# A change to a kernel

A Trainium2 kernel in Tile for eight cores. Each change is traced through the code before it is run; then its result is given, and at the end why.

## The inputs

From the reference program:

~~~python
D_MODEL = 1024
BATCH = 1
SEQ = 2048
DEPTH = 1
N_HEADS = 16
HEAD_DIM = D_MODEL // N_HEADS
N_MIXERS = 2
CHUNK = 64
LEFT_CHUNKS = 8
BAND = (LEFT_CHUNKS + 1) * CHUNK
REL_CLIP = 128
N_REL = (CHUNK - 1) + REL_CLIP + 1
Q_BLOCK = 128
D_FF = int(math.ceil(D_MODEL * 8 / 3 / 256) * 256)
N_A_LAYERS = (DEPTH + N_MIXERS - 1) // N_MIXERS
RMS_EPS = 1e-6
kernel_name = "hybrid_chunkattn_stickbreak_trunk"
_drawn_inputs = setup_float32
def setup_float32(seed: int = 0) -> dict:
    key = jax.random.key(0)
    ks = jax.random.split(key, 12)
    d, f = D_MODEL, D_FF
    nrm = lambda k, shape, fan: jax.random.normal(k, shape, jnp.float32) * (fan ** -0.5)
    gain = lambda k: 1.0 + 0.02 * jax.random.normal(k, (DEPTH, d), jnp.float32)
    return {
        "x": jax.random.normal(ks[0], (BATCH, SEQ, d), jnp.float32),
        "g_pre_mix": gain(ks[1]),
        "g_post_mix": gain(ks[2]),
        "w_qkv": nrm(ks[3], (DEPTH, d, 3 * d), d),
        "w_o": nrm(ks[4], (DEPTH, d, d), d),
        "rel_bias": 0.5 * jax.random.normal(ks[5], (N_A_LAYERS, N_HEADS, N_REL), jnp.float32),
        "g_pre_ffn": gain(ks[6]),
        "g_post_ffn": gain(ks[7]),
        "w_gate": nrm(ks[8], (DEPTH, d, f), d),
        "w_up": nrm(ks[9], (DEPTH, d, f), d),
        "w_down": nrm(ks[10], (DEPTH, f, d), f),
    }
def setup_float32(seed=0):
    import zlib
    import numpy as np
    out = dict(_drawn_inputs(seed))
    spreads = {}
    factors = {'g_post_mix': 3.414, 'g_pre_ffn': 3.305, 'g_post_ffn': 4.957}
    for name, (base, spread) in spreads.items():
        noise = np.random.default_rng([zlib.crc32(name.encode()), seed]).standard_normal(out[name].shape)
        drawn = base * np.exp(spread * noise) if base else spread * noise
        out[name] = __import__('jax').numpy.asarray(drawn.astype(out[name].dtype))
    for name, factor in factors.items():
        out[name] = (out[name] * factor).astype(out[name].dtype)
    return out
def setup_inputs():
    return {k: jnp.asarray(v).astype(jnp.bfloat16) for k, v in setup_float32(0).items()}
~~~

## The kernel

This version passes the check below.

~~~python
import numpy as np
import concourse.bass as bass
import concourse.tile as tile
from concourse import mybir
from concourse.libnrt import (
    PhysicalAddress,
    get_dma_mask_from_physical,
    logical_to_physical_core_id,
)
BF = mybir.dt.bfloat16
F32 = mybir.dt.float32
ACT = mybir.ActivationFunctionType
ALU = mybir.AluOpType
EPS = 1e-6
H = 16
FF = 2816
NF = 22
FORCE = 0
def input_shard_spec():
    return {"x": (None, ("core_a", "core_b", "hbm"), None)}
def _peer(arm, r):
    lg = arm.logical - arm.logical % 8 + r
    me = logical_to_physical_core_id(arm.logical, arm.node_id_4, trn_type="TRN2")
    phys = logical_to_physical_core_id(lg, arm.node_id_4, trn_type="TRN2")
    pa = PhysicalAddress.from_phys(phys)
    return dict(
        pid=pa.pnc,
        routing_id=pa.rid,
        dma_engine_mask=get_dma_mask_from_physical(me, phys),
    )
def _inc(arm, src):
    lg = arm.logical - arm.logical % 8 + src
    me = logical_to_physical_core_id(arm.logical, arm.node_id_4, trn_type="TRN2")
    phys = logical_to_physical_core_id(lg, arm.node_id_4, trn_type="TRN2")
    return bin(get_dma_mask_from_physical(phys, me)).count("1")
def kernel(tc, ins, outs):
    nc = tc.nc
    out = outs[0]
    x_d, wqkv_d, wo_d = ins["x"], ins["w_qkv"], ins["w_o"]
    GROUPS = [list(range(8))]
    POOL, SP = mybir.EngineType.Pool, mybir.EngineType.SP
    from contextlib import ExitStack
    es = ExitStack()
    with es:
        sb = es.enter_context(tc.sbuf_pool(name="sb", bufs=1))
        dr = es.enter_context(
            tc.tile_pool(name="dr", bufs=1, space=bass.MemoryType.DRAM)
        )
        ps = es.enter_context(tc.psum_pool(name="ps", bufs=1))
        def T(name, shape, dtype, offset):
            return sb.tile(shape, dtype, name=name, offset=offset)
        WK, WV, WQ, WO, GA, UP, REST = 0, 16384, 32768, 49152, 65536, 110592, 155648
        cur = [REST]
        def R(name, shape, dtype):
            n = int(np.prod(shape[1:])) * (2 if dtype == BF else 4)
            o = cur[0]
            cur[0] += (n + 31) // 32 * 32
            t = T(name, shape, dtype, o)
            return t
        wk = T("wk", [128, 8, 1024], BF, WK)
        wv = T("wv", [128, 8, 1024], BF, WV)
        wq = T("wq", [128, 8, 1024], BF, WQ)
        wo = T("wo", [128, 8, 1024], BF, WO)
        x_sb = R("x_sb", [128, 2, 1024], BF)
        act0_off = cur[0]
        cur[0] += 5632
        hT = T("hT", [128, 8, 256], BF, act0_off)
        x2 = [x_sb[:, i, :] for i in range(2)]
        gpm = R("gpm", [128, 1024], BF)
        qbd_off = cur[0]
        qbd = R("qbd", [128, 2, 8, 2, 128], BF)
        kt_own = R("kt_own", [128, 8, 256], BF)
        kt_halo = R("kt_halo", [128, 2, 8, 256], BF)
        v_own = R("v_own", [128, 2, H, 65], BF)
        v_halo = R("v_halo", [128, 2, 2, H, 65], BF)
        eb_off = cur[0]
        eb = R("eb", [128, H, 2, 128], BF)
        ident = R("ident", [128, 128], BF)
        anti = R("anti", [128, 128], BF)
        gT = R("gT", [128, 16], F32)
        stat = R("stat", [128, 72], F32)
        mhalf = R("mhalf", [128, 1], F32)
        cnt = R("cnt", [128, 6], F32)
        flag = R("flag", [1, 1], mybir.dt.int32)
        b191 = R("b191", [128, H], BF)
        pass
        def after(inst, *others):
            for o in others:
                tc.add_manual_dep(
                    inst.ins, o.ins.name,
                    mybir.DependencyInfo(mybir.DependencyClass.Sync, mybir.DependencyReason.DATA),
                    reason="bound the loads in flight",
                )
        stream = []
        def load(dst, src, ahead=2, behind=None):
            d = nc.sync.dma_start(out=dst, in_=src)
            if behind is None and len(stream) >= ahead:
                behind = stream[-ahead]
            if behind is not None:
                after(d, behind)
            stream.append(d)
            return d
        rb = T("rb", [H, 192], BF, GA)
        ext = T("ext", [H, 384], BF, GA + 512)
        nb = T("nb", [H, 1], F32, GA + 2048)
        graw = T("graw", [16, 128], BF, GA + 4096)
        x_v = x_d[0].rearrange("(t p) c -> p t c", p=128)
        wqkv_v = wqkv_d[0].rearrange("(k p) c -> p k c", p=128)
        nc.sync.dma_start(out=x_sb[:, 0, :], in_=x_v[:, 0, :])
        nc.scalar.dma_start(out=x_sb[:, 1, :], in_=x_v[:, 1, :])
        nc.sync.dma_start(
            out=graw[0:8, :], in_=ins["g_pre_mix"][0].rearrange("(a b) -> a b", b=128)
        )
        nc.scalar.dma_start(
            out=graw[8:16, :], in_=ins["g_pre_ffn"][0].rearrange("(a b) -> a b", b=128)
        )
        for k0 in range(0, 8, 2):
            load(wk[:, k0 : k0 + 2, :], wqkv_v[:, k0 : k0 + 2, 1024:2048], 99)
        nc.gpsimd.dma_start(out=rb[:], in_=ins["rel_bias"][0])
        warm = T("warm", [128, 128], BF, UP + 4096)
        nc.vector.memset(warm[:], 0.0)
        nc.vector.memset(mhalf[:], -0.5)
        nc.gpsimd.memset(ext[:], 1.0)
        wps = ps.tile([128, 128], F32, name="wps", tag="acc", bufs=3)
        for _ in range(48):
            nc.tensor.matmul(wps[:], lhsT=warm[:], rhs=warm[:], start=True, stop=True)
        nc.gpsimd.memset(anti[:], 0.0)
        nc.gpsimd.affine_select(
            out=anti[:], in_=anti[:], compare_op=ALU.not_equal, fill=1.0, base=-127,
            pattern=[[1, 128]], channel_multiplier=1,
        )
        nc.gpsimd.memset(ident[:], 0.0)
        nc.gpsimd.affine_select(
            out=ident[:], in_=ident[:], compare_op=ALU.not_equal, fill=1.0, base=0,
            pattern=[[-1, 128]], channel_multiplier=1,
        )
        nstat = [0]
        rstd_last = []
        def st_col():
            c = nstat[0]
            nstat[0] += 1
            return stat[:, c : c + 1]
        def rstd_of(last, first=None):
            r, e = st_col(), st_col()
            if first is None:
                nc.gpsimd.tensor_scalar(e, last, EPS, None, ALU.add)
            else:
                f = st_col()
                nc.gpsimd.tensor_scalar(f, first, EPS, None, ALU.add)
                nc.gpsimd.tensor_tensor(e, last, f, ALU.add)
            rstd_last[:] = [nc.gpsimd.tensor_tensor(r, e, mhalf[:], ALU.pow)]
            return r
        sq = [T(f"sq{t}", [128, 1024], BF, UP + 2048 * t) for t in range(2)]
        dg = [T(f"dg{t}", [128, 128], F32, UP + 4608 + 512 * t) for t in range(2)]
        ones = T("ones", [128, 128], F32, UP + 5632)
        nc.vector.memset(ones[:], 1.0)
        rs = []
        for t in range(2):
            ms = st_col()
            if t == 0:
                nc.scalar.activation(sq[t][:], x_sb[:, t, :], ACT.Square, scale=1.0 / 32, accum_out=ms)
            else:
                nc.vector.scalar_tensor_tensor(
                    sq[t][:], x_sb[:, t, :], 1.0 / 1024, x_sb[:, t, :], ALU.mult, ALU.mult, accum_out=ms
                )
            rs.append(rstd_of(ms))
        nc.vector.tensor_scalar(nb[:], rb[:, 191:192], -1.0, None, ALU.mult)
        nc.scalar.activation(ext[:, 64:256], rb[:], ACT.Exp, bias=nb[:], scale=1.0)
        nc.gpsimd.tensor_copy(ext[:, 0:64], ext[:, 64:65].to_broadcast([H, 64]))
        ext_d = dr.tile([H, 384], BF, name="ext_d")
        nc.gpsimd.dma_start(out=ext_d[:], in_=ext[:])
        nc.gpsimd.memset(cnt[:], 0.0)
        gap = T("gap", [H, 192], F32, GA + 8192)
        junk = T("junk", [H, 192], F32, GA + 9216)
        nc.vector.tensor_scalar(gap[:], rb[:], nb[:], None, ALU.add)
        def count(v, lo, hi, c):
            o = junk if v.shape[0] == H else junkl
            nc.vector.scalar_tensor_tensor(o[:], v, lo, v, ALU.max, ALU.is_equal, accum_out=cnt[0 : v.shape[0], c : c + 1])
            nc.vector.scalar_tensor_tensor(o[:], v, hi, v, ALU.min, ALU.is_equal, accum_out=cnt[0 : v.shape[0], c + 1 : c + 2])
        count(gap[:], -40.0, 40.0, 4)
        one = st_col()
        nc.gpsimd.memset(one, 1.0)
        gps = ps.tile([128, 512], F32, name="gps", tag="o", bufs=2)
        nc.tensor.matmul(gps[:, 0:16], lhsT=graw[:], rhs=ident[0:16, 0:16], start=True, stop=True)
        nc.vector.tensor_copy(gT[:], gps[:, 0:16])
        for t in range(2):
            for k0 in (0, 4):
                tp = ps.tile([128, 4, 128], F32, name="tp", tag="st", bufs=3)
                for k in range(4):
                    nc.tensor.matmul(
                        tp[:, k, :], lhsT=x_sb[:, t, (k0 + k) * 128 : (k0 + k + 1) * 128],
                        rhs=anti[:], start=True, stop=True,
                    )
                if k0:
                    for k in range(4):
                        nc.scalar.activation(
                            hT[:, 4 + k, t * 128 : (t + 1) * 128], tp[:, k], ACT.Copy,
                            scale=gT[:, 4 + k : 5 + k],
                        )
                else:
                    nc.vector.tensor_tensor(
                        hT[:, k0 : k0 + 4, t * 128 : (t + 1) * 128], tp[:],
                        gT[:, k0 : k0 + 4].unsqueeze(2).to_broadcast([128, 4, 128]), ALU.mult,
                    )
        for k0 in (0, 4):
            load(wv[:, k0 : k0 + 4, :], wqkv_v[:, k0 : k0 + 4, 2048:3072], behind=stream[1])
        exd = ext_d[:]
        for h0 in (0, 8):
            load(
                eb[:, h0 : h0 + 8],
                bass.AP(exd.tensor, exd.offset + 384 * h0, [[1, 128], [384, 8], [1, 256]]),
                99,
            )
        load(wq[:, :, 0:512], wqkv_v[:, :, 0:512], 99)
        load(wq[:, :, 512:1024], wqkv_v[:, :, 512:1024], behind=stream[5])
        after(nc.gpsimd.memset(v_halo[:], 0.0), rstd_last[0])
        nc.vector.memset(kt_halo[:], 0.0)
        nc.gpsimd.memset(v_own[:, :, :, 64:65], 1.0)
        nc.gpsimd.memset(qbd[:], 0.0)
        kacc = [
            ps.tile([128, 2, 256], F32, name="kacc", tag="acc" if j < 3 else "st", bufs=3) for j in range(4)
        ]
        for k0 in range(0, 8, 2):
            for dt in range(8):
                for k in range(k0, k0 + 2):
                    nc.tensor.matmul(
                        kacc[dt // 2][:, dt % 2, :], lhsT=wk[:, k, dt * 128 : (dt + 1) * 128],
                        rhs=hT[:, k, :], start=(k == 0 and dt % 2 == 0), stop=(k == 7), skip_group_check=True,
                    )
        rps = ps.tile([128, 512], F32, name="rps", tag="o", bufs=2)
        rcol = R("rcol", [128, 2], F32)
        rbc = R("rbc", [128, 256], F32)
        for t in range(2):
            nc.vector.tensor_scalar(dg[t][:], anti[:], rs[t], None, ALU.mult)
            nc.tensor.matmul(rps[:, t * 128 : (t + 1) * 128], lhsT=ones[:], rhs=dg[t][:], start=True, stop=True)
            nc.tensor.matmul(rps[:, 256 + t : 257 + t], lhsT=dg[t][:], rhs=ones[:, 0:1], start=True, stop=True)
        nc.vector.tensor_copy(rbc[:], rps[:, 0:256])
        nc.vector.tensor_copy(rcol[:], rps[:, 256:258])
        for j in range(4):
            nc.vector.tensor_tensor(
                kt_own[:, 2 * j : 2 * j + 2, :], kacc[j][:], rbc[:].unsqueeze(1).to_broadcast([128, 2, 256]), ALU.mult
            )
        vacc = {}
        for i, (t, n) in enumerate(((0, 0), (0, 1), (1, 0), (1, 1))):
            vacc[t, n] = ps.tile([128, 512], F32, name="va", tag="st" if i < 2 else "acc", bufs=3)
        for k0 in (0, 4):
            for t, n in ((0, 0), (0, 1), (1, 0), (1, 1)):
                for k in range(k0, k0 + 4):
                    nc.tensor.matmul(
                        vacc[t, n][:], lhsT=hT[:, k, t * 128 : (t + 1) * 128],
                        rhs=wv[:, k, n * 512 : (n + 1) * 512], start=(k == 0), stop=(k == 7),
                    )
        for t, n in ((0, 0), (0, 1), (1, 0), (1, 1)):
            nc.scalar.activation(
                v_own[:, t, n * 8 : (n + 1) * 8, 0:64], vacc[t, n][:].rearrange("p (h d) -> p h d", d=64),
                ACT.Copy, scale=rcol[:, t : t + 1],
            )
        wg = T("wg", [128, 8, FF], BF, GA)
        wu = T("wu", [128, 8, FF], BF, UP)
        wo_v = wo_d[0].rearrange("(k p) c -> p k c", p=128)
        for k0 in (0, 4):
            load(wo[:, k0 : k0 + 4], wo_v[:, k0 : k0 + 4], 1 if k0 == 0 else 2)
        load(gpm[:], ins["g_post_mix"][0].partition_broadcast(128))
        g_v = ins["w_gate"][0].rearrange("(k p) c -> p k c", p=128)
        u_v = ins["w_up"][0].rearrange("(k p) c -> p k c", p=128)
        for c0 in range(0, FF, 352):
            load(wg[:, :, c0 : c0 + 352], g_v[:, :, c0 : c0 + 352])
            load(wu[:, :, c0 : c0 + 352], u_v[:, :, c0 : c0 + 352])
        pieces = []
        for a in (0, 4):
            pieces.append((kt_own[:, a : a + 4, :], kt_halo, lambda d, a=a: kt_halo[:, d, a : a + 4, :]))
        for t in range(2):
            pieces.append((v_own[:, t], v_halo, lambda d, t=t: v_halo[:, d, t]))
        with tc.collective(
            replica_groups=GROUPS, shared_outs=[kt_halo[:], v_halo[:]], sems=4, alternate_barrier_sems=True
        ) as cc:
            for arm in tc.SwitchCoreId([POOL], n=256):
                rank = arm.logical % 8
                if rank == 7:
                    cc.wait_entry_barrier(synchronizes=[kt_halo[:], v_halo[:]])
                for i, (own, _, slot) in enumerate(pieces):
                    for d in (1, 2):
                        if rank + d < 8:
                            cc.remote_dma(
                                slot(2 - d), own, remote_sem=cc.sems[i], **_peer(arm, rank + d),
                            )
                for i, (_, _, slot) in enumerate(pieces):
                    inc = sum(_inc(arm, rank - d) for d in (1, 2) if rank - d >= 0)
                    if inc:
                        cc.wait_inc(
                            cc.sems[i], inc, acquire=[slot(0), slot(1)], expected_ns=(5000, 5000, 7000, 7000)[i]
                        )
        PB = [T(f"P{j}", [128, 5, 2, 128], BF, WV + 2560 * j if j < 6 else WK + 2560 * (j - 6)) for j in range(10)]
        On = T("On", [128, 1024], BF, WK + 10240)
        OT = T("OT", [128, 8, 128], BF, WK + 12288)
        mg = T("mg", [128, 1024], BF, WK + 14336)
        linv = [R(f"linv{i}", [128, H], F32) for i in range(2)]
        th = [R(f"th{j}", [128, 2, 128], F32) for j in range(2)]
        junkl = R("junkl", [128, H], BF)
        assert cur[0] <= 212863 and nstat[0] <= 72, cur[0]
        def q_proj(m):
            qa = ps.tile([128, 512], F32, name="qa", tag="acc", bufs=3)
            for k in range(8):
                nc.tensor.matmul(
                    qa[:, 0:256], lhsT=wq[:, k, m * 128 : (m + 1) * 128], rhs=hT[:, k, :],
                    start=(k == 0), stop=(k == 7),
                )
            qv = qa[:, 0:256].rearrange("p (t q) -> p t q", q=128)[:, :, ::-1]
            rv = rbc[:].rearrange("p (t q) -> p t q", q=128)[:, :, ::-1]
            for a in range(2):
                sl = slice(64 * a, 64 * a + 64)
                nc.vector.scalar_tensor_tensor(qbd[sl, :, m, a, :], qv[sl], 0.125, rv[sl], ALU.mult, ALU.mult)
        def kt_tile(i, m):
            if i < 4:
                return kt_halo[:, i // 2, m, (i % 2) * 128 : (i % 2 + 1) * 128]
            return kt_own[:, m, (i - 4) * 128 : (i - 3) * 128]
        def v_tile(i, h):
            if i < 4:
                return v_halo[:, i // 2, i % 2, h, :]
            return v_own[:, i - 4, h, :]
        npb = [0]
        pbuf = {}
        def scores(qt, m):
            P = pbuf[qt, m] = PB[npb[0] % 10]
            npb[0] += 1
            for lo, n in ((3, 2), (1, 2), (0, 1)):
                s = ps.tile([128, 2, 2, 128], F32, name="s", tag="st", bufs=3)
                for j in range(n):
                    nc.tensor.matmul(
                        s[:, j], lhsT=kt_tile(qt + lo + j, m), rhs=qbd[:, qt, m], start=True, stop=True,
                    )
                nc.scalar.activation(P[:, lo : lo + n], s[:, 0:n], ACT.Exp)
            ebv = eb[:, 2 * m : 2 * m + 2, ::-1, :].rearrange("p h t q -> p t h q")
            nc.vector.tensor_tensor(P[:, 3:5], P[:, 3:5], ebv, ALU.mult)
            nc.gpsimd.memset(P[64:128, 0, :, 64:128], 0.0)
        ops = {}
        def pv(qt, m):
            P = pbuf[qt, m]
            if m % 2 == 0:
                ops[qt] = ps.tile([128, 4, 65], F32, name="o", tag="o", bufs=2)
            o = ops[qt]
            for a in range(2):
                for i, t in enumerate((3, 4, 1, 2, 0)):
                    nc.tensor.matmul(
                        o[:, 2 * (m % 2) + a, :], lhsT=P[:, t, a, :], rhs=v_tile(qt + t, 2 * m + a),
                        start=(i == 0), stop=(i == 4),
                    )
            if m % 2:
                g = m // 2
                lv = linv[qt][:, 4 * g : 4 * g + 4]
                nc.vector.reciprocal(lv, o[:, :, 64:65].rearrange("p h o -> p (h o)"))
                nc.vector.tensor_tensor(
                    On[:, g * 256 : (g + 1) * 256].rearrange("p (h d) -> p h d", d=64),
                    o[:, :, 0:64], lv.unsqueeze(2).to_broadcast([128, 4, 64]), ALU.mult,
                )
        def out_proj(qt, On, OT, mg):
            for half in range(2):
                tp = ps.tile([128, 4, 128], BF, name="tpo", tag="acc", bufs=3)
                for k in range(4):
                    nc.tensor.transpose(tp[:, k, :], On[:, (4 * half + k) * 128 : (4 * half + k + 1) * 128], ident[:])
                nc.vector.tensor_copy(OT[:, 4 * half : 4 * half + 4], tp[:])
            parts = []
            for n in range(2):
                ma = ps.tile([128, 512], F32, name="ma", tag="acc", bufs=3)
                for k in range(8):
                    nc.tensor.matmul(
                        ma[:], lhsT=OT[:, k, :], rhs=wo[:, k, n * 512 : (n + 1) * 512],
                        start=(k == 0), stop=(k == 7),
                    )
                c = st_col()
                sl = slice(n * 512, (n + 1) * 512)
                nc.scalar.activation(h2[:, sl], ma[:], ACT.Square, scale=1.0 / 32, accum_out=c)
                nc.vector.tensor_tensor(mg[:, sl], ma[:], gpm[:, sl], ALU.mult)
                parts.append(c)
            r = rstd_of(parts[1], parts[0])
            nc.vector.scalar_tensor_tensor(x2[qt], mg, r, x_sb[:, qt, :], ALU.mult, ALU.add)
            c = st_col()
            nc.scalar.activation(h2[:], x2[qt], ACT.Square, scale=1.0 / 32, accum_out=c)
            r2 = rstd_of(c)
            nc.vector.tensor_scalar(h2[:], x2[qt], r2, None, ALU.mult)
        def ffn_in(qt):
            for half in range(2):
                tp2 = ps.tile([128, 4, 128], BF, name="tp2", tag="acc", bufs=3)
                for k in range(4):
                    nc.tensor.transpose(tp2[:, k, :], h2[:, (4 * half + k) * 128 : (4 * half + k + 1) * 128], ident[:])
                nc.vector.tensor_tensor(
                    h2T[qt][:, 4 * half : 4 * half + 4], tp2[:],
                    gT[:, 8 + 4 * half : 12 + 4 * half].unsqueeze(2).to_broadcast([128, 4, 128]), ALU.mult,
                )
        nth = [0]
        def ffn_up(rt, j):
            a = ps.tile([128, 2, 2, 128], F32, name="gu", tag="acc", bufs=3)
            for gi, w in enumerate((wg, wu)):
                for c in range(2):
                    f = 2 * j + c
                    for k in range(8):
                        nc.tensor.matmul(
                            a[:, gi, c, :], lhsT=w[:, k, f * 128 : (f + 1) * 128], rhs=h2T[rt][:, k, :],
                            start=(k == 0), stop=(k == 7),
                        )
            t = th[nth[0] % 2]
            nth[0] += 1
            nc.scalar.activation(t[:], a[:, 0], ACT.Tanh, scale=0.5)
            nc.vector.scalar_tensor_tensor(t[:], t[:], 1.0, a[:, 0], ALU.add, ALU.mult)
            nc.vector.scalar_tensor_tensor(
                act[rt][:, 2 * j : 2 * j + 2, :], t[:], 0.5, a[:, 1], ALU.mult, ALU.mult
            )
        def with_true_max():
            for t in range(2):
                nc.sync.dma_start(out=x_sb[:, t, :], in_=x_v[:, t, :])
            a0 = act[0][:].rearrange("p a b -> p (a b)")
            a1 = act[1][:].rearrange("p a b -> p (a b)")
            fon = [a0[:, 0:1024], a0[:, 1024:2048]]
            P = a0[:, 2048:2688]
            PT = a1[:, 2048:2688].rearrange("p (t q) -> p t q", q=128)
            tab = a1[:, 0:2048].rearrange("p (h t k) -> p h t k", h=8, t=2)
            frb, fext = a0[0:H, 2048:2240], a0[0:H, 2240:2624]
            rbd = ins["rel_bias"][0]
            nc.sync.dma_start(out=frb, in_=rbd)
            nc.sync.dma_start(
                out=b191[:], in_=bass.AP(rbd.tensor, rbd.offset + 191, [[0, 128], [192, H]]),
                allow_slow_non_contiguous=True,
            )
            nc.vector.tensor_copy(fext[:, 64:256], frb)
            nc.vector.tensor_copy(fext[:, 0:64], frb[:, 0:1].to_broadcast([H, 64]))
            nc.vector.tensor_copy(fext[:, 256:384], frb[:, 191:192].to_broadcast([H, 128]))
            fext_d = dr.tile([H, 384], BF, name="fext_d")
            nc.sync.dma_start(out=fext_d[:], in_=fext)
            fd = fext_d[:]
            far = stat[:, nstat[0] : nstat[0] + H]
            nstat[0] += H
            nc.vector.tensor_copy(far, b191[:])
            absent = []
            for slot in range(2):
                c = st_col()
                nc.vector.tensor_scalar(c, v_halo[:, slot, 0, 0, 64:65], -1.0, 3e38, ALU.add, ALU.mult)
                absent.append(c)
            here = st_col()
            nc.vector.memset(here, 0.0)
            ma, mb = st_col(), st_col()
            for g in range(2):
                nc.sync.dma_start(
                    out=tab, in_=bass.AP(fd.tensor, fd.offset + 384 * 8 * g, [[1, 128], [384, 8], [1, 256]])
                )
                for qt in range(2):
                    for hh in range(8):
                        h = 8 * g + hh
                        m, a = h // 2, h % 2
                        sa = ps.tile([128, 4, 128], F32, name="sa", tag="st", bufs=3)
                        sc = ps.tile([128, 4, 128], F32, name="sc", tag="st", bufs=3)
                        for t in range(5):
                            s_t = sa[:, t] if t < 4 else sc[:, 0]
                            nc.tensor.matmul(
                                s_t, lhsT=qbd[:, qt, m, a, :], rhs=kt_tile(qt + t, m), start=True, stop=True
                            )
                        for t in range(5):
                            s_t = sa[:, t] if t < 4 else sc[:, 0]
                            mk = absent[(qt + t) // 2] if qt + t < 4 else here
                            if t < 3:
                                nc.vector.tensor_scalar(s_t, s_t, far[:, h : h + 1], mk, ALU.add, ALU.add)
                            else:
                                nc.vector.scalar_tensor_tensor(s_t, s_t, mk, tab[:, hh, 4 - t], ALU.add, ALU.add)
                        nc.vector.memset(sa[64:128, 0, 64:128], -3e38)
                        nc.vector.memset(sc[0:64, 0, 0:64], -3e38)
                        nc.vector.tensor_reduce(ma, sa[:].rearrange("p t k -> p (t k)"), mybir.AxisListType.X, ALU.max)
                        nc.vector.tensor_reduce(mb, sc[:, 0], mybir.AxisListType.X, ALU.max)
                        nc.vector.tensor_scalar(ma, ma, mb, -1.0, ALU.max, ALU.mult)
                        nc.scalar.activation(P[:, 0:512], sa[:].rearrange("p t k -> p (t k)"), ACT.Exp, bias=ma)
                        nc.scalar.activation(P[:, 512:640], sc[:, 0], ACT.Exp, bias=ma)
                        pt = ps.tile([128, 8, 128], BF, name="pt", tag="acc", bufs=3)
                        for t in range(5):
                            nc.tensor.transpose(pt[:, t], P[:, t * 128 : (t + 1) * 128], ident[:])
                        nc.vector.tensor_copy(PT, pt[:, 0:5])
                        o = ps.tile([128, 4, 65], F32, name="fo", tag="acc", bufs=3)
                        for t in range(5):
                            nc.tensor.matmul(
                                o[:, 0], lhsT=PT[:, t], rhs=v_tile(qt + t, h), start=(t == 0), stop=(t == 4)
                            )
                        lv = linv[qt][:, h : h + 1]
                        nc.vector.reciprocal(lv, o[:, 0, 64:65])
                        nc.vector.tensor_scalar(fon[qt][:, h * 64 : h * 64 + 64], o[:, 0, 0:64], lv, None, ALU.mult)
            for qt in range(2):
                out_proj(
                    qt, fon[qt], a1[:, 0:1024].rearrange("p (k q) -> p k q", q=128), a1[:, 1024:2048]
                )
                ffn_in(qt)
            for qt in range(2):
                for j in range(NF // 2):
                    ffn_up(qt, j)
        def wdt(f):
            return (wd_k[:, f] if f < 8 else wd_v[:, f - 8] if f < 16 else wd_q[:, f - 16])
        order = list(range(16, NF)) + list(range(8, 16)) + list(range(8))
        def down_mms(rt, n, ya):
            for i, f in enumerate(order):
                nc.tensor.matmul(
                    ya[:], lhsT=act[rt][:, f, :], rhs=wdt(f)[:, n * 512 : (n + 1) * 512],
                    start=(i == 0), stop=(i == NF - 1),
                )
        def ffn_down(rt, ya_done=None):
            parts = []
            for n in range(2):
                sl = slice(n * 512, (n + 1) * 512)
                if n == 0 and ya_done is not None:
                    ya = ya_done
                else:
                    ya = ps.tile([128, 512], F32, name="ya", tag="acc", bufs=3)
                    down_mms(rt, n, ya)
                c = st_col()
                nc.scalar.activation(junk3[:, sl], ya[:], ACT.Square, scale=1.0 / 32, accum_out=c)
                nc.vector.tensor_tensor(yg[:, sl], ya[:], gpf[:, sl], ALU.mult)
                parts.append(c)
            r = rstd_of(parts[1], parts[0])
            for n in range(2):
                sl = slice(n * 512, (n + 1) * 512)
                nc.vector.scalar_tensor_tensor(oo[rt][:, sl], yg[:, sl], r, x2[rt][:, sl], ALU.mult, ALU.add)
        def gather(rt):
            out_v = out[0].rearrange("(r t p) c -> p r t c", t=2, p=128)
            with tc.collective(
                replica_groups=GROUPS, shared_outs=[recv[rt][:]], sems=14, alternate_barrier_sems=True
            ) as cc:
                for arm in tc.SwitchCoreId([POOL, SP, mybir.EngineType.Activation], n=256):
                    rank = arm.logical % 8
                    if rank:
                        for n in range(2):
                            cc.remote_dma(
                                recv[rt][:, rank - 1, n], oo[rt][:, n * 512 : (n + 1) * 512],
                                remote_sem=cc.sems[2 * rank - 2 + n], **_peer(arm, 0),
                            )
                    else:
                        cc.wait_entry_barrier(synchronizes=[recv[rt][:]])
                        nc.sync.dma_start(out=out_v[:, 0, rt], in_=oo[rt][:])
                        for n in range(2):
                            for i, s in enumerate((6, 7, 4, 1, 5, 2, 3)):
                                cc.wait_inc(cc.sems[2 * s - 2 + n], _inc(arm, s), acquire=[recv[rt][:, s - 1, n]])
                                eng = nc.sync if (i + n) % 2 else nc.scalar
                                eng.dma_start(
                                    out=out_v[:, s, rt, n * 512 : (n + 1) * 512], in_=recv[rt][:, s - 1, n]
                                )
        for m in range(8):
            q_proj(m)
            if m == 1:
                nc.vector.memset(eb[0:64, :, 0, 0:64], 0.0)
            if m >= 3:
                scores(0, m - 3)
        for m in (5, 6, 7):
            scores(0, m)
        h2 = T("h2", [128, 1024], BF, WQ + 12288)
        h2T = [T("h2T0", [128, 8, 128], BF, WQ + 14336), None]
        act = [T("act0", [128, NF, 128], BF, act0_off), None]
        d_v = ins["w_down"][0].rearrange("(f p) c -> p f c", p=128)
        wd_q = T("wd_q", [128, 6, 1024], BF, WQ)
        for f in range(0, 6, 2):
            load(wd_q[:, f : f + 2], d_v[:, 16 + f : 18 + f])
        for m in range(8):
            pv(0, m)
            if m < 5:
                scores(1, m)
        out_proj(0, On[:], OT[:], mg[:])
        scores(1, 5)
        pv(1, 0)
        pv(1, 1)
        scores(1, 6)
        pv(1, 2)
        pv(1, 3)
        scores(1, 7)
        ffn_in(0)
        ffn_up(0, 0)
        pv(1, 4)
        pv(1, 5)
        ffn_up(0, 1)
        pv(1, 6)
        pv(1, 7)
        ju = 2
        out_proj(1, On[:], OT[:], mg[:])
        h2T[1] = T("h2T1", [128, 8, 128], BF, eb_off + 5632)
        for j in range(ju, 9):
            ffn_up(0, j)
        ffn_in(1)
        wd_v = T("wd_v", [128, 8, 1024], BF, WV)
        for f in range(0, 8, 2):
            load(wd_v[:, f : f + 2], d_v[:, 8 + f : 10 + f])
        wd_k = T("wd_k", [128, 8, 1024], BF, WK)
        for f in range(0, 8, 2):
            load(wd_k[:, f : f + 2], d_v[:, f : f + 2])
        act[1] = T("act1", [128, NF, 128], BF, eb_off)
        ffn_up(0, 9)
        ffn_up(0, 10)
        count(linv[0][:], 1e-25, 1e10, 0)
        count(linv[1][:], 1e-25, 1e10, 2)
        fps = ps.tile([128, 512], F32, name="fps", tag="o", bufs=2)
        nc.tensor.matmul(fps[0:1, 0:6], lhsT=one, rhs=cnt[:], start=True, stop=True)
        tot = st_col()
        nc.vector.tensor_reduce(tot[0:1], fps[0:1, 0:6], mybir.AxisListType.X, ALU.add)
        nc.vector.tensor_scalar(flag[:], tot[0:1], float(4 * 128 * H + 2 * 192 * H + FORCE), None, ALU.not_equal)
        for j in range(NF // 2):
            ffn_up(1, j)
        unsafe = nc.values_load(flag[0:1, 0:1], min_val=0, max_val=1)
        ya_first = ps.tile([128, 512], F32, name="ya_first", tag="o", bufs=2)
        for arm in tc.Switch(unsafe, 2):
            if arm:
                with_true_max()
            down_mms(0, 0, ya_first)
        recv = [T("recv0", [128, 7, 2, 512], BF, WO), None]
        gpf = T("gpf", [128, 1024], BF, qbd_off + 5632)
        load(gpf[:], ins["g_post_ffn"][0].partition_broadcast(128), 99)
        oo = [T(f"oo{i}", [128, 1024], BF, qbd_off + 7680 + 2048 * i) for i in range(2)]
        yg = T("yg", [128, 1024], BF, qbd_off + 11776)
        junk3 = T("junk3", [128, 1024], BF, qbd_off + 13824)
        ffn_down(0, ya_first)
        gather(0)
        recv[1] = T("recv1", [128, 7, 2, 512], BF, GA)
        ffn_down(1)
        gather(1)
~~~

## The check

Each version is built for the chip and then run in the instruction-level simulator with its race detector on. The run must end, and the outputs must be finite and agree with the reference within bounds. A version can fail by a data race, a semaphore race, a deadlock, NaN or inf, wrong values, a read of memory that it has not written, or a refusal by the build. The simulator fills memory that was never written with NaN and refuses most reads of bytes that still belong to an earlier tile. Tile gives a tile its slot at its first write; tiles of one tag take their slots in the order in which the code first writes them, while other ready work may be reordered; a deadlock over slots is found when the kernel is built.

## Change 1, to the kernel above

~~~diff
--- before.py
+++ after.py
@@ -177,7 +177,6 @@
             o = junk if v.shape[0] == H else junkl
             nc.vector.scalar_tensor_tensor(o[:], v, lo, v, ALU.max, ALU.is_equal, accum_out=cnt[0 : v.shape[0], c : c + 1])
             nc.vector.scalar_tensor_tensor(o[:], v, hi, v, ALU.min, ALU.is_equal, accum_out=cnt[0 : v.shape[0], c + 1 : c + 2])
-        count(gap[:], -40.0, 40.0, 4)
         one = st_col()
         nc.gpsimd.memset(one, 1.0)
         gps = ps.tile([128, 512], F32, name="gps", tag="o", bufs=2)
@@ -585,6 +584,7 @@
         act[1] = T("act1", [128, NF, 128], BF, eb_off)
         ffn_up(0, 9)
         ffn_up(0, 10)
+        count(gap[:], -40.0, 40.0, 4)
         count(linv[0][:], 1e-25, 1e10, 0)
         count(linv[1][:], 1e-25, 1e10, 2)
         fps = ps.tile([128, 512], F32, name="fps", tag="o", bufs=2)
@@ -594,11 +594,11 @@
         nc.vector.tensor_scalar(flag[:], tot[0:1], float(4 * 128 * H + 2 * 192 * H + FORCE), None, ALU.not_equal)
         for j in range(NF // 2):
             ffn_up(1, j)
+        ya_first = ps.tile([128, 512], F32, name="ya_first", tag="o", bufs=2)
+        down_mms(0, 0, ya_first)
         unsafe = nc.values_load(flag[0:1, 0:1], min_val=0, max_val=1)
-        ya_first = ps.tile([128, 512], F32, name="ya_first", tag="o", bufs=2)
-        for arm in tc.Switch(unsafe, 2):
-            if arm:
-                with_true_max()
+        with tc.If(unsafe == 1, preferred_fallthrough_block=False):
+            with_true_max()
             down_mms(0, 0, ya_first)
         recv = [T("recv0", [128, 7, 2, 512], BF, WO), None]
         gpf = T("gpf", [128, 1024], BF, qbd_off + 5632)
~~~

### Trace

1. The diff, in order.
   - Hunk 1 removes `count(gap[:], -40.0, 40.0, 4)` from the prologue. It touches `gap`, `junk` and `cnt` columns 4 and 5.
   - Hunk 2 puts the same call after `ffn_up(0, 10)`.
   - Hunk 3 moves `ya_first` (tag "o") and one `down_mms(0, 0, ya_first)` ahead of `values_load`. It replaces the two-arm Switch by an If that runs `with_true_max()` and a second `down_mms`.

2. Hunk 3, PSUM. `fps` and `ya_first` are the last two tiles of tag "o", which has 2 bufs. The earlier `o` tiles end with `pv(1, 7)`, so both slots can be had. `ya_first` is [128, 512] F32, 2048 bytes, exactly one bank.

3. Hunk 3, values. Does the second `down_mms` add to the first?
   - Trip i=0 uses f=16 with `start=True`, trip 11 uses f=13 with neither flag, and trip 21 uses f=7 with `stop=True`.
   - The Trainium skill's PSUM page says that the first matmul's flag clears the written bits of the bank and overwrites.
   - The second group therefore replaces the first. On the usual path the If is skipped and the first sum stands. This closes.

4. Hunk 3, operands. Are `act[0]` and the `wd` tiles ready before the first `down_mms`? `ffn_up(0, j)` has run for j=0..10, filling blocks 0..21. `wd_q`, `wd_v` and `wd_k` have their loads above. Inside the If, `with_true_max` rewrites `act[0]` through `a0` and refills it with `ffn_up` before the second `down_mms`. Nothing is missing.

5. Hunks 1 and 2, bytes.
   - `gap` is [16, 192] F32 at GA + 8192: 768 bytes, GA+8192 to GA+8960.
   - `junk` is GA+9216 to GA+9984.
   - `wg = T("wg", [128, 8, FF], BF, GA)` takes 8*2816*2 = 45056 bytes, GA to GA+45056. It covers both.

6. Order in the code.
   - `gap` is written in the prologue by `nc.vector.tensor_scalar(gap[:], rb[:], nb[:], None, ALU.add)`.
   - `wg` is first written by `load(wg[:, :, c0 : c0 + 352], ...)` at c0=0; the middle trip is c0=1408 and the last c0=2464.
   - `ffn_up(0, 0)` to `ffn_up(0, 10)` then read `wg`.
   - Only after these does `count` read `gap` and first write `junk`.
   - Before the change, both accesses to `gap` and `junk` preceded the first `wg` load, so the reuse of the region followed program order.

7. Who waits for whom? `gap` has a later reader, so its release depends on the two `scalar_tensor_tensor` calls in `count`. The first `wg` load needs the bytes of `gap`, hence that release. Those two calls write `junk`, whose bytes lie inside `wg` and whose first write now stands after that of `wg`. If overlapping tiles take their bytes in the order of first writes, `junk` needs the release of `wg`. The cycle is then `wg` → `gap` release → `count` → `junk` → `wg` release → readers of `wg`, which cannot start before `wg` is loaded.

8. Could reordering break the cycle? `count` needs only `gap`, `cnt` and `junk` as data, and the vector engine could run it early while `wg` is held. That requires `junk` to get bytes ahead of `wg`, whose first write is earlier in the code. The stated order covers tiles of one tag, and these have different names, so the printed lines leave this escape open. If it holds, the values are right.

9. Could the `wg` load go ahead with `gap` still live? Then `count` would read weight bytes, which is a read of memory holding another tile's data. It would be met later, in the simulator, and only if the build did not hold the load back.

10. Other places. `cnt` is zeroed in the prologue and the `fps` matmul follows all three counts. The flag constant 4*128*16 + 2*192*16 is unchanged, and `count` still adds 2*192*16. `junkl` is defined before the late calls. These agree.

11. Forecast. Hunk 3 holds. The moved `count(gap[:], ...)` places a read of `gap` and the first write of `junk` behind the first write of `wg`, which owns the same bytes. A circular wait over that space, found when the kernel is built, is met first. A foreign read is the second candidate, and an early reordered count is the path to a pass.

Verdict before the run: it deadlocks (chance of passing: 25 in 100).

### Result

The version deadlocked.

~~~text
concourse.bass_interp.DeadlockException: Deadlock detected!
Tile recv0_6494 (needed by I-6533, InstRemoteDMABroadcastHostgenTriggerAnt from kernel.py::517) is waiting for a slot of tag 'offset=49152 bytes=14336 bufs=1 align_bytes=32' of pool 'sb' (bufs=1); live tiles on the bytes of that tag's free slots: wo_105.
Tile gpf_6495 (needed by I-6496, InstDMACopy from kernel.py::96) is waiting for a slot of tag 'offset=173056 bytes=2048 bufs=1 align_bytes=32' of pool 'sb' (bufs=1); live tiles on the bytes of that tag's free slots: qbd_109.
Tile wg_385 (needed by I-390, InstDMACopy from kernel.py::96) is waiting for a slot of tag 'offset=65536 bytes=45056 bufs=1 align_bytes=32' of pool 'sb' (bufs=1); live tiles on the bytes of that tag's free slots: gap_215.
Tile wd_k_3947 (needed by I-3948, InstDMACopy from kernel.py::96) is waiting for a slot of tag 'offset=0 bytes=16384 bufs=1 align_bytes=32' of pool 'sb' (bufs=1); live tiles on the bytes of that tag's free slots: OT_3014, On_3013, mg_3015.
If tiles on the same bytes must be live at the same time, give one of them other bytes, for example with offset= or a larger ring window.
Core 0, ins I-392, InstDMACopy from kernel.py::96 deadlocked waiting for instruction I-390, InstDMACopy from kernel.py::96 to complete in instruction I-392
Core 0, ins I-394, InstDMACopy from kernel.py::96 deadlocked waiting for instruction I-392, InstDMACopy from kernel.py::96 to complete in instruction I-394
Core 0, ins I-3518, InstMatmult from kernel.py::396 deadlocked waiting for instruction I-390, InstDMACopy from concourse/ker
~~~

## Trying a fix

Step 7 found this: `wg_385`, 45056 bytes at 65536, needed by load I-390, waits for live `gap_215`. I-392, I-394 and matmul I-3518 wait behind it. A repair must finish the `gap` count before `wg`; only 31 bytes above 212832 remain for moving 768.

~~~diff
--- before.py
+++ after.py
@@ -255,4 +255,5 @@
                 ACT.Copy, scale=rcol[:, t : t + 1],
             )
+        count(gap[:], -40.0, 40.0, 4)
         wg = T("wg", [128, 8, FF], BF, GA)
         wu = T("wu", [128, 8, FF], BF, UP)
@@ -585,5 +586,4 @@
         ffn_up(0, 9)
         ffn_up(0, 10)
-        count(gap[:], -40.0, 40.0, 4)
         count(linv[0][:], 1e-25, 1e10, 0)
         count(linv[1][:], 1e-25, 1e10, 2)
~~~

The count stays behind the K and V projections in the code but now writes `junk` and reads `gap` before the first `wg` load, so both releases precede it without a cycle. No bytes are added and the total in `cnt` is unchanged. The remaining risk is the If with the hoisted `down_mms`, which the deadlock kept from running; its PSUM slot, restart flag and operands look sound. Chance of passing: 86 in 100.

The patched version passed the check.

The run confirms that finishing `count` before `wg` ends the deadlock; the patched version was not run on a chip. It cures the fault and gives up `count`'s place after `ffn_up(0, 10)`. The If arm's values and hunk 3 alone are unproven. "A repair must finish the `gap` count before `wg`" is too strong: `act0_off` + 4096 to `act0_off` + 5632, 1536 bytes that no tile holds before `act0`, could hold `gap` and `junk`, with the count placed after the first `wg` load but before `ffn_up(0, 0)`, which first writes `act0`. That would not allow the count its place after `ffn_up(0, 10)` either.

## Why change 1 failed

The rule is that a tile's bytes are free only after its last access, read or write, and that overlapping tiles placed by offset keep their first writes in program order. It comes from the message's "live tiles" and from Tile's slot rules. Before the change the early `count(gap[:], ...)` ended both uses ahead of the loads.

The build stops while the instructions are being ordered, so no program exists and nothing reaches a chip.

The trace in hindsight. Step 7 decided it: "The first `wg` load needs the bytes of `gap`, hence that release" is what the message prints. Its link through `junk` was conditional; Tile's order of first writes for overlapping offset tiles supplies the condition, though the printed message lists no `junk` tile as waiting. That order also closes step 8's escape. The result settles step 9: the load was held back, so no foreign read was met. Step 3's restart of the sum was not reached in the failing version, but hunk 3 stands unaltered in the patched version, which passed; a pass does not show that the If's arm was taken.

To carry over. When a change moves a read of a scratch tile later, check whether a tile on the same bytes is first written in between, and whether anything that the moved read waits for, the bytes of its own output included, waits for that later tile to be loaded or released.
